# A change to a kernel

A Trainium2 kernel in raw Bass. Each change is traced through the code before it is run; then its result is given, and at the end why.

## The inputs

From the reference program:

~~~python
D_MODEL = 2048
BATCH = 1
SEQ = 256
DEPTH = 1
PLE_DIM = 256
MIX_WIDTH = D_MODEL
HG_KEY = 128
HG_VAL = 128
HG_WIDTH = MIX_WIDTH // 2
HG_HEADS = HG_WIDTH // HG_KEY
ATT_HEAD_DIM = 128
ATT_WIDTH = MIX_WIDTH - HG_WIDTH
ATT_HEADS = ATT_WIDTH // ATT_HEAD_DIM
DILATED_BRANCHES = ((128, 1), (512, 4), (2048, 16))
ATT_BLOCK = 128
CHUNK = 64
D_FF = 5632
CONV_WIDTH = 3
EPS = 1e-6
IN_SIZES = (HG_WIDTH, HG_WIDTH, HG_WIDTH, HG_WIDTH, ATT_WIDTH, ATT_WIDTH, ATT_WIDTH)
IN_COLS = sum(IN_SIZES)
Q_BLOCK = 128
MIX_WIDTH_2 = D_MODEL
DIFF_HEADS = 4
DIFF_QK_DIM = 128
DIFF_V_DIM = 2 * DIFF_QK_DIM
DIFF_WIDTH = DIFF_HEADS * DIFF_V_DIM
GMLP_CHUNK = 128
GMLP_GROUPS = 8
GMLP_GROUP_DIM = 128
GMLP_WIDTH = GMLP_GROUPS * GMLP_GROUP_DIM
IN_DIM = 3 * DIFF_HEADS * 2 * DIFF_QK_DIM // 2 * 2 // 2 * 1 + 0
IN_DIM = 2 * (DIFF_HEADS * 2 * DIFF_QK_DIM) + DIFF_WIDTH + 2 * GMLP_WIDTH
NUM_BUCKETS = 32
MAX_DISTANCE = 128
FFN_HIDDEN = ((8 * D_MODEL // 3 + 255) // 256) * 256
def setup_inputs(seed=0):
    out = dict(first_inputs(seed))
    for name, value in second_inputs(seed + 1).items():
        if name != "x":
            out[name + "_2"] = value
    return out
def setup_inputs(seed=0):
    import zlib
    import numpy as np
    out = dict(_drawn_inputs(seed))
    spreads = {}
    factors = {'conv_b': 2.922,
     'ffn_norm_g_2': 2.906,
     'lambda_q1_2': 5.532,
     'lambda_k2_2': 64.0,
     'subln_g_2': 3.622,
     'gmlp_ln_g_2': 5.632,
     'gmlp_ln_b_2': 23.254,
     'gmlp_b_2': 4.703}
    for name, (base, spread) in spreads.items():
        noise = np.random.default_rng([zlib.crc32(name.encode()), seed]).standard_normal(out[name].shape)
        drawn = base * np.exp(spread * noise) if base else spread * noise
        out[name] = __import__('jax').numpy.asarray(drawn.astype(out[name].dtype))
    for name, factor in factors.items():
        out[name] = (out[name] * factor).astype(out[name].dtype)
    return out
~~~

## The kernel

This version passes the check below. Parts that the changes do not touch are left out, as marked.

~~~python
import itertools
from contextlib import ExitStack
import concourse.bass as bass
import numpy as np
from concourse import mybir
ALU = mybir.AluOpType
ACT = mybir.ActivationFunctionType
AX = mybir.AxisListType
F32 = mybir.dt.float32
F32R = mybir.dt.float32r
U32 = mybir.dt.uint32
P = 128
S = 256
# ... lines 14 to 31 left out
HALVES = {"out1": 10, "down1": 36, "down1b": 38, "pg1": 40, "out2": 54, "down2": 80, "down2b": 80, "pg2": 80}
# ... lines 33 to 35 left out
H_AFTER = {"out1": "up", "down1": "pg1", "pg1": "in2", "out2": "glu", "down2": "pg2", "pg2": "out"}
# ... lines 37 to 41 left out
SEVEN = {"down2": (3, 5, 7, 9, 11, 13, 15, 17), "down2b": (3, 5, 7, 9, 11, 13, 15, 17)}
SEVEN_BEFORE = {"down2": 0, "down2b": 8}
# ... lines 44 to 51 left out
PHASES = [("in1", 7, 8, 4), ("out1", 2, 8, 4), ("pe1", 1, 2, 1), ("up", 11, 8, 4), ("down1", 1, 22, 11),
          ("down1b", 1, 22, 11), ("pe2", 1, 2, 1), ("pg1", 2, 8, 4), ("in2", 5, 8, 4), ("out2", 2, 8, 4),
          ("glu", 11, 8, 4), ("down2", 1, 22, 11), ("down2b", 1, 22, 11), ("pg2", 2, 8, 4)]
OUT_PIECES = [(0, 0, 1024), (0, 1024, 1024), (1, 0, 512), (1, 512, 512), (1, 1024, 512)]
FIRST_HALVES = 5
RAW = 4
# ... lines 58 to 74 left out
def stream_plan():
    plan, chunk, group, used = {}, 0, 0, [0] * RAW
    last = [None] * RAW
    for name, iters, body, per in PHASES:
        uses = [len(range(s, body, RAW)) for s in range(RAW)]
        back = [[RAW] * body for _ in range(2)]
        for i in range(iters):
            for j in range(body):
                c = chunk + i * body + j
# ... lines 84 to 86 left out
        plan[name] = dict(iters=iters, body=body, per=per, chunk=chunk, group=group,
                          used=list(used), uses=uses, back=back)
        chunk += iters * body
        group += 2 * IN1_ROWS if name == "in1" else 0
        used = [u + iters * n for u, n in zip(used, uses)]
    return plan
def two_blocks_program(nc: bass.Bass, t: dict, out: bass.AP):
    plan = stream_plan()
    ctx = ExitStack()
    with ctx:
# ... lines 97 to 99 left out
        def sem(name):
            if name not in sems:
                sems[name] = ctx.enter_context(nc.semaphore(name))
            return sems[name]
# ... lines 104 to 125 left out
        with nc.sbuf_tensor("ff_r", [P, 16 * S], F32R) as ff_r:
# ... lines 127 to 146 left out
        at = 0
# ... lines 148 to 210 left out
        sums_high = {"down2": xa_r[:, 0:1536], "down2b": ff_r[:, 0:1536]}
        form_slots = {"down2": [xw(1536 + 1024 * n, 1024) for n in range(2)], "down2b": [ffw(1536 + 1024 * n, 1024) for n in range(2)]}
        form_factors = {"down2": [xa_r[:, 1536 + 1024 * n:1536 + 1024 * (n + 1)] for n in range(2)],
                        "down2b": [ff_r[:, 1536 + 1024 * n:1536 + 1024 * (n + 1)] for n in range(2)]}
        first_product = {"down2": xw(3584, 512), "down2b": ffw(3584, 512)}
        product_sums = {ph: [form_slots[ph][0][:, 0:512], form_slots[ph][0][:, 512:1024]] for ph in SEVEN}
# ... lines 217 to 267 left out
        def chunk_no(ph, i, j):
            return plan[ph]["chunk"] + i * plan[ph]["body"] + j
        def seven_no(ph, c):
            return SEVEN_BEFORE[ph] + SEVEN[ph].index(c)
        def tile_step(first):
            return FORM_STEP if 4 * FORM_TILES[0] <= first < 4 * FORM_TILES[-1] else 1
        def landed_count(ph, j):
            return (plan[ph]["used"][j % RAW] + j // RAW + 1) * 16
        def iterations(eng, ph, body, peel=0, unroll=False, tail=0):
            n = plan[ph]["iters"]
# ... lines 278 to 294 left out
        def _(sp):
            def weight(w, k0, nk, c0, n, step=1):
                return w.rearrange("(k p) n -> p k n", p=P)[:, k0:k0 + step * (nk - 1) + 1:step, bass.ds(c0, n)]
            def load(ph, i, j, src, peeled=True):
                pl = plan[ph]
                s = j % RAW
                c = chunk_no(ph, i, j)
# ... lines 302 to 307 left out
            def columns(ph, mats, width, kts=KT, at=None, order=None, peel=0, column=None, after=None):
                def body(i):
                    for j in range(plan[ph]["body"]):
# ... lines 311 to 378 left out
                    at={1: both(put_queries(0), put_queries(2)), 2: both(take_queries(0), take_queries(2)),
                        5: both(put_queries(1), put_queries(3)), 6: both(take_queries(1), take_queries(3))},
                    column=lambda i: 1024 * IN1_ORDER[i], after=lambda i: store_bias() if i == 0 else None)
            def load_row(name, src):
                sp.dma_start(gain_row[name], src.broadcast_to([P, D])).then_inc(sem("gain_row_landed"), 16)
            def load_down_row(i):
                sp.wait_ge(sem("up_low"), plan["up"]["iters"])
                load_row("down1", t["ln_ffn_post"])
            def load_final_row(i):
                if i == 0:
                    sp.wait_ge(sem("chunks_multiplied"), plan["pg2"]["chunk"])
                    load_row("out", t["final_norm_g_2"].rearrange("(o d) -> o d", o=1))
            def put_p(n):
                sp.wait_ge(sem("p_turned"), n)
                sp.dma_start(p_dram, p_turned[n - 1]).then_inc(sem("p_landed"), 16)
            def take_p(n):
                sp.wait_ge(sem("p_landed"), 96 * n - 64)
                for j in range(4):
                    column = bass.AP(p_dram.tensor, p_dram.offset + P * j, [[512, 32], [32 * 512, 4], [1, P]])
                    sp.dma_start(block_rows(p_in[n - 1], j), column).then_inc(sem("p_landed"), 16)
            def load_p(n, src):
                sp.dma_start(p_in[n - 1].rearrange("p (a d) -> p a d", a=2), src).then_inc(sem("p_landed"), 16)
            def load_second_p(i):
                sp.wait_ge(sem("up_product"), plan["up"]["iters"])
                sp.wait_ge(sem("p_landed"), 96)
                load_p(2, t["p_2"][0, 0].rearrange("(a p) d -> p a d", p=P))
            def put_away(ph):
                no = int(ph[-1])
                sp.wait_ge(sem("pe_read"), 4 * no)
                sp.dma_start(embeds_dram[no - 1], pe_out[ph]).then_inc(sem("pe_stored"), 16)
            def spread_bias(i):
                sp.wait_ge(sem("bias_stored"), 16)
                rows = bias_dram[:, 0:S + P - 1].rearrange("h (o c) -> h o c", o=1).broadcast_to([4, P, S + P - 1])
                sp.dma_start(skewed_dram[:, :, 0:S + P - 1], rows).then_inc(sem("bias_stored"), 16)
            def take_back(ph):
                no = int(ph[-1])
                sp.wait_ge(sem("pe_stored"), 16 * no)
                sp.dma_start(pe_back[ph], embeds_dram[no - 1]).then_inc(sem("pe_loaded"), 16)
            def take_first(i):
                sp.wait_ge(sem("chunks_multiplied"), plan["down1"]["chunk"])
                take_back("pe1")
            def take_second():
                sp.wait_ge(sem("h_ready"), H_READY["pg2"] + 4)
                sp.wait_ge(sem("chunks_multiplied"), plan["pg2"]["chunk"])
                take_back("pe2")
            def put_blocks(n):
                sp.wait_ge(sem("blocks_turned"), n + BEFORE_GLU)
                sp.dma_start(turned_dram, block_turned).then_inc(sem("blocks_stored"), 16)
            def take_blocks(n):
                sp.wait_ge(sem("blocks_stored"), n * 16 + 16 * BEFORE_GLU)
                for j in range(4):
                    sp.dma_start(block_rows(staged, j), block_column(turned_dram, j)).then_inc(sem("blocks_loaded"), 16)
            def put_up_blocks(i, gr):
                sp.wait_ge(sem("blocks_turned"), i * 2 + (gr + 1 + IN1_TURNS))
                sp.dma_start(up_turned_dram, up_block_turned).then_inc(sem("blocks_stored"), 16)
            def take_up_blocks(i, gr):
                sp.wait_ge(sem("blocks_stored"), i * 32 + (16 * gr + 16 + 16 * IN1_TURNS))
                for j in range(4):
                    sp.dma_start(block_rows(up_staged, j), block_column(up_turned_dram, j)).then_inc(sem("blocks_loaded"), 16)
            def paired(ph, w, c0, at):
                for j in range(plan[ph]["body"]):
# ... lines 440 to 446 stand in the diff
                sp.wait_ge(sem("forms_low"), e)
                sp.dma_start(forms_dram[:, first:first + 1024] if isinstance(e, int) else forms_dram[:, bass.ds(first, 1024)],
                             forms[:, :].bitcast(F32)).then_inc(sem("forms_stored"), 16)
# ... lines 450 to 456 stand in the diff
                    sp.wait_ge(sem("turned"), TURNED["up"] + 4)
                    sp.wait_ge(sem("rows_squared"), ROWS_SQUARED["up"] + 4)
                    for n in range(3):
                        sp.dma_start(h_dram[n], h_parts[n]).then_inc(sem(f"h_put{min(n, 1)}"), 16)
                else:
                    take_up_blocks(i - 1, 1)
            def take_h(i):
                sp.wait_ge(sem("up_summed1"), plan["up"]["iters"])
                for n in range(3):
                    sp.dma_start(h_parts[n], h_dram[n]).then_inc(sem("h_back"), 16)
            def earlier(f):
                return lambda i: None if isinstance(i, int) and i == 0 else f(i)
            def h_block_dram(ph, q):
                return turned_dram if (ph, q) in (("pg1", 3), ("pg2", 3)) else up_turned_dram
            def put_h_blocks(ph, q):
                n = h_block_no(ph, q)
                sp.wait_ge(sem("blocks_turned"), n + 1)
                sp.wait_ge(sem("blocks_loaded"), 64 * (n - ((ph, q) in (("pg1", 3), ("pg2", 3)))))
                sp.dma_start(h_block_dram(ph, q), h_turned[ph][q]).then_inc(sem("blocks_stored"), 16)
            def take_h_blocks(ph, q):
                sp.wait_ge(sem("blocks_stored"), 16 * (h_block_no(ph, q) + 1))
                if ph == "pg1":
                    sp.wait_ge(sem("blocks_loaded"), 64 * h_block_no(ph, q))
                elif (ph, q) == ("pg2", 3):
                    pass
                elif q and ph != "glu":
                    sp.wait_ge(sem("factor_ready"), FACTOR[ph] + q)
                elif q >= 2:
                    sp.wait_ge(sem("factor_ready"), FACTOR[ph] + q - 1)
                for j in range(4):
                    sp.dma_start(block_rows(h_staged[ph][q], j), block_column(h_block_dram(ph, q), j)) \
                        .then_inc(sem("last_blocks_loaded" if (ph, q) == ("pg2", 3) else "blocks_loaded"), 16)
            def at_step(n, f):
                return lambda i: f() if isinstance(i, int) and i == n else None
            sp.wait_ge(sem("attended"), 1)
            load_p(1, t["p"][0, 0].rearrange("(a p) d -> p a d", p=P))
            load_row("out1", t["ln_mix_post"])
            columns("out1", [(t["w_out"][0], 0), (t["w_out"][0], 512)], 1024, order=OUT_ORDER,
                    at={7: lambda i: put_p(1) if i == 0 else None, 0: lambda i: take_p(1) if i == 1 else None})
            embedding("pe1", t["w_pe"][0])
            columns("up", [(t["w_up"][0], 0), (t["w_up"][0], FF)], 512, peel=2,
                    at={1: earlier(lambda i: put_up_blocks(i - 1, 0)), 2: earlier(lambda i: take_up_blocks(i - 1, 0)),
                        5: earlier(lambda i: put_up_blocks(i - 1, 1)), 6: put_h},
                    after=lambda i: put_away("pe1") if isinstance(i, int) and i == 0 else None)
            w = t["w_down"][0]
            columns("down1", [(w, 0), (w, 512)], 1024, kts=FT,
                    at={1: lambda i: put_up_blocks(plan["up"]["iters"] - 1, 0), 2: lambda i: take_up_blocks(plan["up"]["iters"] - 1, 0),
                        5: lambda i: put_up_blocks(plan["up"]["iters"] - 1, 1), 6: lambda i: take_up_blocks(plan["up"]["iters"] - 1, 1),
                        9: take_h, 11: load_second_p, 13: load_down_row, 14: take_first,
                        19: lambda i: put_p(2), 20: lambda i: take_p(2)})
            columns("down1b", [(w, 1024), (w, 1536)], 1024, kts=FT, at={6: spread_bias})
            embedding("pe2", t["pl_w_up_2"][0])
            columns("pg1", [(t["w_pg"][0], 0), (t["w_pg"][0], 512)], 1024,
                    peel=1,
                    at={4: at_step(0, lambda: put_h_blocks("pg1", 2)),
                        5: lambda i: put_h_blocks("in2", 0) if i else (take_h_blocks("pg1", 2), put_h_blocks("pg1", 3)),
                        6: lambda i: take_h_blocks("in2", 0) if i else take_h_blocks("pg1", 3),
                        7: lambda i: put_h_blocks("in2", 1) if i else put_away("pe2")})
            sp.wait_ge(sem("pe_stored"), 32)
            sp.wait_ge(sem("bias_stored"), 32)
            for hd in range(4):
# ... lines 518 to 521 left out
                .then_inc(sem("bs_landed"), 16)
            sp.wait_ge(sem("mixed_squared"), 16)
            for n, name in enumerate(["gmlp_ln_g_2", "gmlp_ln_b_2"]):
                sp.dma_start(ln_rows[n], t[name].broadcast_to([P, 1024])).then_inc(sem("ln_rows_landed"), 16)
            def put_ws(i):
                if i == 1:
                    sp.wait_ge(sem("ws_turned"), 1)
                    sp.wait_ge(sem("blocks_loaded"), 64 * (h_block_no("in2", 3) + 1))
                    sp.dma_start(up_turned_dram, ws_turned).then_inc(sem("bias_stored"), 16)
            def take_ws(i):
                if i == 1:
                    sp.wait_ge(sem("bias_stored"), 48)
                    for j in range(4):
                        sp.dma_start(block_rows(ws_staged, j), block_column(up_turned_dram, j)).then_inc(sem("bias_landed"), 16)
            def put_maps(n):
                def put(i):
                    if i == 1 + n // 2:
                        sp.wait_ge(sem("blocks_turned"), BEFORE_MAPS + n + 1)
                        sp.wait_ge(sem("blocks_loaded"), 64 * (BEFORE_MAPS + n))
                        sp.dma_start(turned_dram, map_turned).then_inc(sem("blocks_stored"), 16)
                return put
            def take_maps(n):
                def take(i):
                    if i == 1 + n // 2:
                        sp.wait_ge(sem("blocks_stored"), 16 * (BEFORE_MAPS + n + 1))
                        for j in range(4):
                            sp.dma_start(block_rows(map_blocks[n], j), block_column(turned_dram, j)).then_inc(sem("blocks_loaded"), 16)
                return take
            columns("in2", [(t["w_in_2"][0], 0), (t["w_in_2"][0], 512)], 1024, peel=5,
                    at={0: at_step(0, lambda: take_h_blocks("in2", 1)), 1: put_maps(2), 2: both(take_maps(2), put_ws),
                        3: both(at_step(0, lambda: put_h_blocks("in2", 2)), take_ws),
                        4: both(at_step(0, lambda: take_h_blocks("in2", 2)), put_maps(0)),
                        5: both(take_maps(0), put_maps(3)),
                        6: lambda i: (at_step(0, lambda: put_h_blocks("in2", 3))(i), put_maps(1)(i), take_maps(3)(i)),
                        7: both(at_step(0, lambda: take_h_blocks("in2", 3)), take_maps(1))},
                    column=lambda i: 1024 * IN2_ORDER[i])
            def put_units(gr):
                n = BEFORE_UNITS + gr
                sp.wait_ge(sem("blocks_turned"), n + 1)
                sp.wait_ge(sem("blocks_loaded"), 64 * n)
                sp.dma_start(turned_dram, map_turned).then_inc(sem("blocks_stored"), 16)
            def take_units(gr):
                sp.wait_ge(sem("blocks_stored"), 16 * (BEFORE_UNITS + gr + 1))
                for j in range(4):
                    sp.dma_start(block_rows(unit_blocks[gr], j), block_column(turned_dram, j)).then_inc(sem("blocks_loaded"), 16)
            columns("out2", [(t["w_out_2"][0], 0), (t["w_out_2"][0], 512)], 1024, peel=2,
                    at={1: at_step(0, lambda: put_units(0)), 2: at_step(0, lambda: take_units(0)),
                        4: at_step(1, lambda: put_h_blocks("glu", 0)),
                        5: lambda i: put_units(1) if i == 0 else take_h_blocks("glu", 0),
                        6: lambda i: take_units(1) if i == 0 else put_h_blocks("glu", 1),
                        7: at_step(1, lambda: take_h_blocks("glu", 1))})
            def glu_fifth(i):
                if isinstance(i, int) and i == 0:
                    take_h_blocks("glu", 2)
                elif not isinstance(i, int) or i >= 3:
                    put_forms(i - 2)
            columns("glu", [(t["ffn_w1_2"][0], 0), (t["ffn_w3_2"][0], 0)], 512, peel=3,
                    at={4: at_step(0, lambda: put_h_blocks("glu", 2)), 5: glu_fifth,
                        6: lambda i: put_h_blocks("glu", 3) if isinstance(i, int) and i == 0 else put_blocks(i),
                        7: lambda i: take_h_blocks("glu", 3) if isinstance(i, int) and i == 0 else take_blocks(i)})
            w = t["ffn_w2_2"][0]
# ... lines 583 to 589 stand in the diff
                        6: at_step(0, lambda: take_h_blocks("pg2", 3)), 7: load_final_row})
            for no, (a, c0, n) in enumerate(OUT_PIECES):
                sp.wait_ge(sem("out_rows_too"), no + 1)
                sp.dma_start(out[0, a * P:(a + 1) * P, c0:c0 + n], final_rows[:, a, c0:c0 + n]).then_inc(sem("out_stored"), 16)
            sp.wait_ge(sem("out_stored"), 16 * (len(OUT_PIECES) + 1))
        ATT_SCALE = float(P) ** -0.5
        def bank(n, k=1):
            return ps[:, n:n + k, :].rearrange("p b c -> p (b c)")
        def sum_at(name, a, n):
            return tok[:, NORMS[name] + 4 * a + n:NORMS[name] + 4 * a + n + 1]
        def halves(gr):
            return ps[:, 4 * gr:4 * gr + 4, :]
        def block_half(ap, m, u):
            return ap.rearrange("p n (b u m) -> p n b u m", u=2, m=m)[:, :, :, u, :]
        def of_half(ap, a):
            return ap.rearrange("p (n a t) -> p n a t", a=2, t=P)[:, :, a, :]
        def level_half(l, a):
            return e_ring[l % 2][:, 1024 * a:1024 * (a + 1)].rearrange("p (n t) -> p n t", t=P)
        def later_queries(l, n):
            m = 64 >> (l - 1)
            first = e_ring[l % 2][:, n * P + m:(n + 1) * P]
            return bass.AP(first.tensor, first.offset, [list(first.ap[0]), [1024 - m, 2], [2 * m, 64 // m], [1, m]])
        def x_bank(q):
            return 4 + 2 * (q % 2)
        @block.gpsimd
        def _(pool):
            n_pool = [0]
            def then(ins):
                n_pool[0] += 1
                ins.then_inc(sem("pool_order"), 1)
                pool.wait_ge(sem("pool_order"), n_pool[0])
            then(pool.memset(ident[:, :], 0.0))
            pool.affine_select(out=ident[:, :], in_=ident[:, :], compare_op=ALU.not_equal, fill=1.0,
                               base=0, pattern=[[-1, P]], channel_multiplier=1).then_inc(sem("ident_ready"), 1)
            then(pool.memset(mirror, 0.0))
            pool.affine_select(out=mirror, in_=mirror, compare_op=ALU.not_equal, fill=1.0,
                               base=1 - P, pattern=[[1, P]], channel_multiplier=1).then_inc(sem("ident_ready"), 1)
            pool.memset(ones[:, :], 1.0).then_inc(sem("const_ready"), 1)
            pool.memset(eps[:, :], EPS).then_inc(sem("const_ready"), 1)
            pool.wait_ge(sem("rb_landed"), 16)
            for b, a, e in bucket_runs():
                last = pool.tensor_copy(bias_row[0:4, a:e], rb_in[0:4, b:b + 1].broadcast_to([4, e - a]))
            last.then_inc(sem("bias_row_ready"), 1)
            for l in range(7):
                m = 64 >> l
                for a in range(2):
                    half = level_mask[:, l, a, :].rearrange("p (b m) -> p b m", m=m)
                    then(pool.memset(half, 1.0))
                    then(pool.affine_select(out=half, in_=half, compare_op=ALU.is_ge, fill=0.0, base=-m * a,
                                            pattern=[[-2 * m, 64 // m], [0, m]], channel_multiplier=1))
                    then(pool.affine_select(out=half, in_=half, compare_op=ALU.is_ge, fill=0.0, base=m * a + m - 1,
                                            pattern=[[2 * m, 64 // m], [0, m]], channel_multiplier=-1))
            then(pool.memset(reset, 1.0))
            then(pool.memset(reset.rearrange("p (c t) -> p c t", t=CHUNK)[:, :, 0:1], 0.0))
            pool.wait_ge(sem("modulo_ready"), 2)
            then(pool.memset(count, 1.0))
            then(pool.affine_select(out=count[:, 0:P], in_=count[:, 0:P], compare_op=ALU.is_ge, fill=0.0,
                                    base=1 - P, pattern=[[1, P]], channel_multiplier=1))
            for b in range(3):
                then(pool.tensor_tensor(count[:, b * P:(b + 1) * P], count[:, b * P:(b + 1) * P],
                                        modulo if b else mirrored_modulo, ALU.add))
# ... lines 651 to 677 left out
            def glu_lows(i):
# ... lines 679 to 685 left out
                last.then_inc(sem("glu_low"), 1)
# ... lines 687 to 695 left out
        def _(act):
            A = nc.scalar.activation
            def high(ph, i, j):
                pl = plan[ph]
# ... lines 700 to 702 left out
                c = chunk_no(ph, i, j)
                act.wait_ge(sem(f"raw_landed{s}"), (i * pl["uses"][s] + (pl["used"][s] + j // RAW + 1)) * 16)
                if c >= SPLIT if isinstance(c, int) else True:
                    act.wait_ge(sem("chunks_multiplied"), c - SPLIT + 1)
                seven = ph in SEVEN and i == 0 and j in SEVEN[ph]
# ... lines 708 to 713 left out
            def high_halves(ph, i, j):
                pl = plan[ph]
                c = chunk_no(ph, i, j)
                act.wait_ge(sem(f"raw_landed{j % RAW}"), (i * pl["uses"][j % RAW] + (pl["used"][j % RAW] + j // RAW + 1)) * 16)
                if c >= SPLIT:
                    act.wait_ge(sem("chunks_multiplied"), c - SPLIT + 1)
# ... lines 720 to 728 left out
            def mixed_square(name, n, gr, chunks, half):
# ... lines 730 to 735 left out
                act.wait_ge(sem("chunks_multiplied"), chunks)
# ... lines 737 to 770 left out
            def stream(ph, at=None, peel=0, unroll=False, tail=0, started=False, late=False):
                at = at or {}
                last = ph == NPH[-1]
                final = (plan[ph]["iters"] - 1, plan[ph]["body"] - 1)
                def body(i):
                    for j in range(plan[ph]["body"]):
                        if not (last and i == plan[ph]["iters"] - 1 and j + SPLIT >= plan[ph]["body"]) \
# ... lines 778 to 847 left out
            def rows(no, dst, gr, f):
                act.wait_ge(sem("chunks_multiplied"), 8 * IN1_ROWS + 4 * no + 4)
# ... lines 850 to 860 left out
            def query_evacuation(no):
                act.wait_ge(sem("chunks_multiplied"), 8 * IN1_ROWS + 4 * no + 4)
# ... lines 863 to 931 left out
            def done(ph, i, j):
                return chunk_no(ph, i, j) + 1
# ... lines 934 to 938 left out
            def embed_group(ph, n):
# ... lines 940 to 942 left out
                else:
                    act.wait_ge(sem("chunks_multiplied"), chunk_no(ph, 0, n // 2) + 1)
# ... lines 945 to 970 left out
            def up_evacuation(i, gr):
                act.wait_ge(sem("chunks_multiplied"), done("up", i, 4 * gr + 3))
# ... lines 973 to 1001 left out
            def silu_gate(i):
                act.wait_ge(sem("chunks_multiplied"), done("glu", i, 6 if in_turn("glu", i) else 3))
# ... lines 1004 to 1041 left out
            ups = plan["up"]["iters"]
# ... lines 1043 to 1065 left out
            def sigmoid(ph, n):
                act.wait_ge(sem("chunks_multiplied"), done(ph, n // 2, 6 + n if in_turn(ph, n // 2) else 4 * (n % 2) + 3))
# ... lines 1068 to 1081 left out
            def map_evacuation(n):
                act.wait_ge(sem("chunks_multiplied"), done("in2", n // 2, 6 + n if n < 2 else 4 * (n % 2) + 3))
# ... lines 1084 to 1089 left out
            def unit_gelu(gr):
                act.wait_ge(sem("chunks_multiplied"), done("in2", 4, 4 * gr + 3))
# ... lines 1092 to 1102 left out
            def gate_gelu(gr):
                act.wait_ge(sem("chunks_multiplied"), done("in2", 2, 4 * gr + 3))
# ... lines 1105 to 1109 left out
            def diff_values(gr):
                act.wait_ge(sem("chunks_multiplied"), done("in2", 3, 4 * gr + 3))
# ... lines 1112 to 1170 left out
                0: steps({0: lambda: factor_high(0), 1: lambda: row_squares("glu", 1)}),
                2: steps({1: lambda: staged_high("glu", 0)}),
                3: steps({0: lambda: factor_high(1)}),
                4: steps({1: lambda: staged_high("glu", 1)}),
                7: steps({0: lambda: row_squares("glu", 0), 1: lambda: row_squares("glu", 2)})})
# ... lines 1176 to 1179 left out
            glus = plan["glu"]["iters"]
            def copy_first_product(ph):
                act.wait_ge(sem("chunks_multiplied"), chunk_no(ph, 0, SEVEN[ph][-1]) + 1)
                A(first_product[ph], bank(4), ACT.Copy).then_inc(sem("first_product"), 1)
            stream("down2", unroll=True, at={
                2: lambda i: glu_high(glus - 1),
                SEVEN["down2"][-1]: lambda i: copy_first_product("down2")})
            stream("down2b", unroll=True, at={
                4: lambda i: staged_high("pg2", 0),
                12: lambda i: staged_high("pg2", 1),
                SEVEN["down2b"][-1]: lambda i: copy_first_product("down2b")})
# ... lines 1191 to 1195 left out
                1: steps({0: lambda: staged_high("pg2", 2)}),
                3: steps({0: last_staged_high, 1: lambda: sigmoid("pg2", 2)}),
                4: steps({1: lambda: row_squares("out", 2)}),
                6: steps({0: lambda: sigmoid("pg2", 0)}),
                7: steps({0: lambda: (sigmoid("pg2", 1), row_squares("out", 0))})})
            act.wait_ge(sem("h_ready"), H_READY["out"] + 2)
            def last_sigmoid(a):
                A(sigmoids["pg2"][1][:, 512 * a:512 * (a + 1)], bank(2 + a), ACT.Sigmoid).then_inc(sem("last_sigmoid"), 1)
# ... lines 1204 to 1217 left out
            act.wait_ge(sem("chunks_multiplied"), done("pg2", 1, 7))
# ... lines 1219 to 1226 left out
        def _(pe):
# ... lines 1228 to 1264 left out
            def group_free(ph, i, gr):
# ... lines 1266 to 1282 left out
                elif ph == "down1":
                    pe.wait_ge(sem("up_rows"), plan["up"]["iters"] * 2 + (gr - 1))
                elif ph == "glu" and isinstance(i, int) and i == 0:
                    pe.wait_ge(sem("h_ready"), H_READY["glu"] + 3 + gr)
                elif ph in ("glu", "down2"):
                    n = plan["glu"]["iters"] if ph == "down2" else i
# ... lines 1289 to 1291 left out
                elif ph == "down2b":
# ... lines 1293 to 1307 left out
            def last_chunks(x, gr, i, j0):
# ... lines 1309 to 1317 left out
                pe.wait_ge(sem("w_lo_ready"), chunk_no(NPH[-1], i, j0 + 1) + 1)
                part_of(j0 + 1, 0, 2, 2).then_inc(sem("half_multiplied"), 1)
                part_of(j0, 1, 0, 4).then_inc(sem("chunks_multiplied"), 1)
                part_of(j0 + 1, 1, 0, 4).then_inc(sem("chunks_multiplied"), 1)
            def stream(ph, x, ready=None, order=None, at=None, middle=None, tail=0, peel=0, unroll=False, inside=None):
                pl = plan[ph]
                per = pl["per"]
                name, base = ready
                def body(i):
                    for j in range(pl["body"]):
# ... lines 1328 to 1339 left out
                        else:
                            pe.wait_ge(sem("w_lo_ready"), chunk_no(ph, i, j) + 1)
# ... lines 1342 to 1346 left out
                        if opening:
# ... lines 1348 to 1358 left out
                            last.then_inc(sem("chunks_multiplied"), 1)
                            continue
                        if ph == NPH[-1] and i == pl["iters"] - 1 and j >= pl["body"] - 2:
# ... lines 1362 to 1384 left out
                        last.then_inc(sem("chunks_multiplied"), 1)
# ... lines 1386 to 1390 left out
            def eight_products(ph, j, hi, lo):
# ... lines 1392 to 1394 left out
                for a in range(2):
                    for n, k in enumerate(range(first, first + 4 * tile_step(first), tile_step(first))):
                        x, c = g[:, k, :], slice(n * 512, (n + 1) * 512)
                        last = three(2 * gr + a, x[:, a * P:(a + 1) * P], x[:, S + a * P:S + (a + 1) * P], hi[:, c], lo[:, c],
                                     first == 0 and n == 0, j == plan[ph]["body"] - 1 and n == 3)
                return last
            def seven_products(ph, j, hi, lo):
                no, n = seven_no(ph, j), SEVEN[ph].index(j)
                begin, end = n == 0, j == SEVEN[ph][-1]
# ... lines 1404 to 1419 left out
            def landed_forms(ph, n):
                before = len(range(n % 2, len(SEVEN["down2"]), 2)) if ph == "down2b" else 0
                return 16 * (before + n // 2 + 1)
            def paired(ph, name):
                for j in range(plan[ph]["body"]):
                    pe.wait_ge(sem(name), (j // 2 if j in SEVEN[ph] else (EIGHT[j][1] + 3 * tile_step(EIGHT[j][1])) // 4) + 1)
                    pe.wait_ge(sem("w_lo_ready"), chunk_no(ph, 0, j) + 1)
                    products = seven_products if j in SEVEN[ph] else eight_products
                    products(ph, j, w_hi[j % SPLIT][:, :], w_lo[j % SPLIT][:, :]).then_inc(sem("chunks_multiplied"), 1)
            def embedding(ph, after, turned):
                no = int(ph[-1])
                pe.wait_ge(sem("p_ready"), no)
                for j in range(2):
                    pe.wait_ge(sem("w_lo_ready"), chunk_no(ph, 0, j) + 1)
# ... lines 1434 to 1448 left out
                    last.then_inc(sem("chunks_multiplied"), 1)
# ... lines 1450 to 1645 left out
            paired("down2", "glu_low")
            paired("down2b", "glu_low")
            stream("pg2", xa, ("factor_ready", FACTOR["pg2"]), unroll=True)
        @block.vector
        def _(dve):
# ... lines 1651 to 1656 left out
            def low(ph, i, j):
                pl = plan[ph]
                if j >= pl["body"]:
                    i, j = i + 1, j - pl["body"]
                dve.wait_ge(sem("w_hi_ready"), chunk_no(ph, i, j) + 1)
                V.tensor_tensor(w_lo[j % SPLIT][:, :], raw[j % RAW][:, :], w_hi[j % SPLIT][:, :].bitcast(F32),
                                ALU.subtract).then_inc(sem("w_lo_ready"), 1)
            def low_halves(ph, i, j, no):
# ... lines 1665 to 1668 left out
                dve.wait_ge(sem("w_hi_ready"), chunk_no(ph, i, j) + 1)
# ... lines 1670 to 1757 left out
            def stream(ph, evac=None, peel=0, at=None, unroll=False, tail=0, started=False, before=None, early=False):
                pl = plan[ph]
# ... lines 1760 to 1762 left out
                def skipped(i, j):
                    late = {"out1": 1, "down1b": 1}.get(ph, 0)
                    return isinstance(i, int) and (i == pl["iters"] - 1 and j >= pl["body"] - late
# ... lines 1766 to 1768 left out
                def body(i):
                    for j in range(pl["body"]):
# ... lines 1771 to 1773 left out
                        if early and q == per - 1:
                            dve.wait_ge(sem("chunks_multiplied"), chunk_no(ph, i, j) + 1)
                            evac(i, gr)
                        if not (last and i == pl["iters"] - 1 and j + SPLIT >= pl["body"]):
                            if last and (i, j + SPLIT) == (pl["iters"] - 1, pl["body"] - 1):
# ... lines 1779 to 1783 left out
                        if evac and not early and q == per - 1 and not (last and (i, j) == (pl["iters"] - 1, pl["body"] - 1)):
                            dve.wait_ge(sem("chunks_multiplied"), chunk_no(ph, i, j) + 1)
# ... lines 1786 to 1891 left out
            def late_queries():
                dve.wait_ge(sem("chunks_multiplied"), 16)
# ... lines 1894 to 2131 left out
            ups = plan["up"]["iters"]
# ... lines 2133 to 2273 left out
                   at={0: steps({0: lambda: factor_low(0)}), 2: steps({0: lambda: factor_product(1), 1: lambda: staged_low("glu", 0)}),
                       3: steps({0: lambda: factor_low(1)}), 4: steps({1: lambda: staged_low("glu", 1)}),
                       6: lambda i: turn_h("glu", 2 * i), 7: lambda i: turn_h("glu", 2 * i + 1)})
            def glu_product(i, gr):
                if gr == 0:
                    return
                dve.wait_ge(sem("glu_gate_ready"), i + 1)
                dve.wait_ge(sem("blocks_turned"), i + BEFORE_GLU)
                for a in range(2):
                    last = V.scalar_tensor_tensor(glu_rows[:, a, :], bank(2 + a), tok[:, NORMS["glu"] + 12 + a:NORMS["glu"] + 13 + a],
                                                  glu_gate[:, a, :], ALU.mult, ALU.mult)
                last.then_inc(sem("glu_product"), 1)
                dve.wait_ge(sem("glu_product"), i + 1)
                if not (isinstance(i, int) and i == 0):
                    dve.wait_ge(sem("glu_low"), i)
                dve.wait_ge(sem("blocks_stored"), i * 16 + 16 * BEFORE_GLU)
                for a in range(2):
                    last = V.transpose(block_columns(block_turned, a), glu_rows[:, a, :].rearrange("p (k j c) -> p k j c", k=4, c=32))
                last.then_inc(sem("blocks_turned"), 1)
            stream("glu", glu_product, peel=1,
                   at={0: first(lambda: row_sums("glu")), 1: first(lambda: (norm_scale("glu"), staged_low("glu", 2))),
                       3: first(lambda: staged_low("glu", 3))})
            def early_sums(ph, c):
                no = seven_no(ph, c)
                dve.wait_ge(sem(f"raw_landed{c % RAW}"), landed_count(ph, c))
                n = SEVEN[ph].index(c)
                dve.wait_ge(sem("chunks_multiplied"), chunk_no(ph, 0, c - 4) + 1 if n >= 2 else plan[ph]["chunk"])
                blocks = raw[c % RAW][:, :].rearrange("p (k b n) -> p b k n", k=2, b=2)
                V.tensor_tensor(sums[no % 2][:, 0:1024].rearrange("p (k n) -> p k n", k=2), blocks[:, 1],
                                raw[c % RAW][:, 0:1024].rearrange("p (k n) -> p k n", k=2), ALU.subtract).then_inc(sem("sums"), 1)
            def late_sums(ph, c):
                no, r, t_ = seven_no(ph, c), raw[c % RAW], sums[seven_no(ph, c) % 2]
                dve.wait_ge(sem("sums"), 3 * no + 1)
                V.tensor_tensor(r[:, 512:1024], r[:, 1536:2048], t_[:, 0:512], ALU.subtract).then_inc(sem("sums"), 1)
                dve.wait_ge(sem("sums"), 3 * no + 2)
                V.tensor_tensor(t_[:, 1024:1536], r[:, 1024:1536], r[:, 512:1024], ALU.subtract).then_inc(sem("sums"), 1)
            def low_sums(ph, c):
                no = seven_no(ph, c)
                dve.wait_ge(sem("sums_high"), no + 1)
                V.tensor_tensor(sums_low[no % 2], sums[no % 2], sums_high[ph].bitcast(F32), ALU.subtract).then_inc(sem("sums_low"), 1)
            def block_of(n, a):
                return h_rows[:, a, 512 * n:512 * (n + 1)]
            def merge_products(ph, n):
                dve.wait_ge(sem("first_product"), 1 + n // 2)
                u, u3 = product_sums[ph]
                V.tensor_tensor(block_of(n, 0), block_of(n, 0), first_product[ph], ALU.add)
                then(V.tensor_tensor(u, first_product[ph], bank(6), ALU.add))
                V.tensor_tensor(u3, u, bank(7), ALU.add)
                then(V.tensor_tensor(u, u, bank(5), ALU.add))
            def add_group(n, gr):
                hq = row_quad(h_rows, n + gr)
                V.tensor_tensor(hq, hq, halves_of(bank(2 * gr, 2)), ALU.add).then_inc(sem("h_ready"), 1)
            def first_group(ph, n):
                then(V.tensor_tensor(block_of(n, 1), block_of(n, 1), product_sums[ph][1], ALU.add))
                add_group(n, 0)
            def second_group(ph, n):
                u, u3 = product_sums[ph]
                V.tensor_tensor(block_of(n + 1, 0), block_of(n + 1, 0), u, ALU.add)
                V.tensor_tensor(u3, u3, bank(5), ALU.add).then_inc(sem("products_read"), 1)
                dve.wait_ge(sem("products_read"), 1 + n // 2)
                then(V.tensor_tensor(block_of(n + 1, 1), block_of(n + 1, 1), u3, ALU.add))
            def paired(ph, n, at):
                done_at = SEVEN[ph][-1]
                for j in range(plan[ph]["body"]):
# ... lines 2338 to 2348 stand in the diff
                        early_sums(ph, j + 4)
                    if j == done_at:
                        merge_products(ph, n)
                    if j == done_at + 1:
                        first_group(ph, n)
                    if j in at:
                        at[j]()
                    if j == done_at + 2:
                        second_group(ph, n)
            paired("down2", 0, {19: lambda: turn_h("pg2", 0), 21: lambda: early_sums("down2b", SEVEN["down2b"][0])})
            paired("down2b", 2, {4: lambda: staged_low("pg2", 0), 6: lambda: turn_h("pg2", 1), 12: lambda: staged_low("pg2", 1),
                                 19: lambda: turn_h("pg2", 2), 21: lambda: turn_h("pg2", 3)})
            def final_gain(n):
                dve.wait_ge(sem("h_ready"), H_READY["out"] + n + 1)
                if n == 0:
                    dve.wait_ge(sem("gain_row_landed"), 16 * GAIN_ROW_NO["out"])
                gain = gain_row["out"][:, 512 * n:512 * (n + 1)].rearrange("p (o c) -> p o c", o=1).broadcast_to([P, 2, 512])
                return V.tensor_tensor(row_quad(final_rows, n), row_quad(h_rows, n), gain, ALU.mult)
            stream("pg2", lambda i, gr: gate("pg2", 2 * i + gr) if (i, gr) != (1, 1) else None,
                   at={0: steps({1: lambda: final_gain(0)}), 1: steps({0: lambda: staged_low("pg2", 2)}), 2: steps({1: lambda: final_gain(1)}),
                       3: steps({0: lambda: staged_low("pg2", 3)}), 6: steps({1: lambda: final_gain(2)})}, unroll=True)
            at = NORMS["out"]
            for a in range(2):
                dve.wait_ge(sem("last_sigmoid"), a + 1)
                g3 = sigmoids["pg2"][1][:, 512 * a:512 * (a + 1)]
                then(V.tensor_tensor(g3, g3, pe_rows["pe2"][3][:, 512 * a:512 * (a + 1)], ALU.mult))
                hq = row_quad(h_rows, 3)[:, a, :]
                V.tensor_tensor(hq, hq, g3, ALU.add).then_inc(sem("last_added"), 1)
                dve.wait_ge(sem("last_added"), a + 1)
                V.tensor_tensor(row_quad(final_rows, 3)[:, a, :], hq, gain_row["out"][:, 1536:2048], ALU.mult)\
                    .then_inc(sem("final_gained"), 1)
                dve.wait_ge(sem("rows_squared"), ROWS_SQUARED["out"] + 3)
                dve.wait_ge(sem("last_squared"), a + 1)
                V.tensor_reduce(tok[:, at + 8 + a:at + 9 + a], tok[:, at + 4 * a:at + 4 * a + 4], AX.X, ALU.add)\
                    .then_inc(sem("tokens_summed"), 1)
                dve.wait_ge(sem("tokens_rooted"), NORM_NO["out"] + a)
                dve.wait_ge(sem("final_gained"), a + 1)
                V.reciprocal(tok[:, at + 12 + a:at + 13 + a], tok[:, at + 10 + a:at + 11 + a]).then_inc(sem("out_scale_ready"), 1)
                dve.wait_ge(sem("out_scale_ready"), a + 1)
                for half, c0, n in OUT_PIECES:
                    if half == a:
                        o = final_rows[:, a, c0:c0 + n]
                        V.tensor_scalar(o, o, tok[:, at + 12 + a:at + 13 + a], None, ALU.mult).then_inc(sem("out_rows_too"), 1)
_INS = ["x", "p", "ln_mix_pre", "w_in", "lb_logits", "hgrn_norm", "w_out", "ln_mix_post", "ln_ffn_pre", "w_up", "conv_w",
        "conv_b", "w_down", "ln_ffn_post", "w_pe", "w_pg", "p_2", "w_in_2", "w_out_2", "attn_norm_g_2", "ffn_norm_g_2",
        "final_norm_g_2", "lambda_q1_2", "lambda_k1_2", "lambda_q2_2", "lambda_k2_2", "subln_g_2", "rel_bias_2",
        "gmlp_ln_g_2", "gmlp_ln_b_2", "gmlp_ws_2", "gmlp_b_2", "ffn_w1_2", "ffn_w3_2", "ffn_w2_2", "pl_w_up_2",
        "pl_w_gate_2"]
def kernel(**inputs):
    import numpy as _np
    import concourse.bacc as _bacc
    from concourse import mybir as _mybir
    from concourse.bass_utils import run_bass_kernel_spmd as _run
    nc = _bacc.Bacc("TRN2", target_bir_lowering=False, num_devices=1, dynamic_dma_scratch_size=1024)
    arrays, args = {}, {}
    for name in _INS:
        a = _np.ascontiguousarray(inputs[name])
        arrays[f"in_{name}_dram"] = a
        args[name] = nc.dram_tensor(f"in_{name}_dram", a.shape, _mybir.dt.from_np(a.dtype), kind="ExternalInput").ap()
    out = nc.dram_tensor("out_0_dram", (1, S, D), _mybir.dt.float32, kind="ExternalOutput").ap()
    two_blocks_program(nc, args, out)
    r = _run(nc, [arrays], core_ids=[0])
    return r.results[0]["out_0_dram"]
~~~

## The check

Each version is built for the chip and then run in the instruction-level simulator with its race detector on. The run must end, and the outputs must be finite and agree with the reference within bounds. A version can fail by a data race, a semaphore race, a deadlock, NaN or inf, wrong values, a read of memory that it has not written, or a refusal by the build. The simulator fills memory that was never written with NaN and refuses most reads of bytes that still belong to an earlier tile. The race detector takes semaphore waits and drains, with what follows from them, as order. Queue order serves between TensorE's matmuls and transposes, except in the row-tile case below; on another engine it does not order a compute instruction's write after an earlier compute instruction's read, whatever the distance. It also counts as data races, when nothing orders them, two engines on one PSUM bank and 32-partition quadrant, reads included; two matmuls from different row tiles of one tiling mode into one bank and quadrant; and two Pool instructions in which different Q7 cores both read or both write the same 16 partitions, the cores being counted from each operand's start partition. A wait on an engine's compute instruction covers its earlier compute instructions. Most reads of SBUF or PSUM bytes last written under another tensor's name are refused, padding included.

## Change 1, to the kernel above

~~~diff
--- before.py
+++ after.py
@@ -440,7 +440,7 @@
                     if j in at:
                         at[j]()
                     load(ph, 0, j, weight(w, 2 * j - 1, 2, c0, 1024, FORM_STEP) if j in SEVEN[ph] else weight(w, EIGHT[j][1], 4, c0 + 512 * EIGHT[j][0], 512, tile_step(EIGHT[j][1])))
-                    if j - 2 in SEVEN[ph]:
+                    if j - 2 in SEVEN[ph] and (ph == "down2" or j >= SEVEN[ph][2]):
                         take_forms(ph, j - 2)
             def put_forms(e):
                 first = (e - 1) * 1024
@@ -450,7 +450,10 @@
             def take_forms(ph, c):
                 n, first = SEVEN[ph].index(c), (c // 2 - 1) * 1024
                 sp.wait_ge(sem("forms_stored"), 16 * (c // 2))
-                sp.wait_ge(sem("chunks_multiplied"), chunk_no(ph, 0, c - 4) + 1 if n >= 2 else plan[ph]["chunk"])
+                sp.wait_ge(sem("chunks_multiplied"), chunk_no(ph, 0, c - 4) + 1 if n >= 2 else plan["down2"]["chunk"])
+                if ph == "down2b" and n < 2:
+                    sp.wait_ge(sem("glu_low"), plan["glu"]["iters"])
+                    sp.wait_ge(sem("chunks_multiplied"), chunk_no("down2", 0, SEVEN["down2"][n - 2]) + 1)
                 sp.dma_start(form_factors[ph][n % 2].bitcast(F32), forms_dram[:, first:first + 1024]).then_inc(sem(f"forms_landed{n % 2}"), 16)
             def put_h(i):
                 if isinstance(i, int) and i == 0:
@@ -583,7 +586,8 @@
             paired("down2", w, 0,
                    at={6: lambda: put_blocks(plan["glu"]["iters"]), 7: lambda: take_blocks(plan["glu"]["iters"])})
             paired("down2b", w, 1024,
-                   at={4: lambda: (put_h_blocks("pg2", 0), take_h_blocks("pg2", 0)), 13: lambda: (put_h_blocks("pg2", 1), take_h_blocks("pg2", 1))})
+                   at={0: lambda: take_forms("down2b", SEVEN["down2b"][0]), 2: lambda: take_forms("down2b", SEVEN["down2b"][1]),
+                       4: lambda: (put_h_blocks("pg2", 0), take_h_blocks("pg2", 0)), 13: lambda: (put_h_blocks("pg2", 1), take_h_blocks("pg2", 1))})
             columns("pg2", [(t["pl_w_gate_2"][0], 0), (t["pl_w_gate_2"][0], 512)], 1024, peel=2,
                     at={2: at_step(1, take_second), 4: at_step(0, lambda: (put_h_blocks("pg2", 2), take_h_blocks("pg2", 2))),
                         5: at_step(0, lambda: put_h_blocks("pg2", 3)),
@@ -2338,11 +2342,11 @@
                     if j == plan[ph]["body"] - 1:
                         dve.wait_ge(sem("chunks_multiplied"), chunk_no(ph, 0, plan[ph]["body"]))
                         add_group(n, 1)
-                    if j == 0 and ph == "down2":
-                        early_sums(ph, 3)
                     low(ph, 0, j + SPLIT)
                     if j + SPLIT in SEVEN[ph]:
                         low_sums(ph, j + SPLIT)
+                    if j == 0 and ph == "down2":
+                        early_sums(ph, 3)
                     if j + 3 in SEVEN[ph]:
                         late_sums(ph, j + 3)
                     if j + 4 in SEVEN[ph] and j:
~~~

### Trace

1. The hunks in order.
 - Hunk 1, SP `paired`: the automatic `take_forms(ph, j - 2)` in down2b is kept only for `j >= SEVEN[ph][2]`.
 - Hunk 2, `take_forms`: the first two takes wait for down2's starting chunk. In down2b they also wait for `glu_low` and one down2 chunk. The destination is `form_factors`, the semaphore `forms_landed{n%2}`.
 - Hunk 3: `at` entries 0 and 2 of down2b call `take_forms` for `SEVEN["down2b"][0]` and `[1]`.
 - Hunk 4, DVE `paired`: down2's `early_sums(ph, 3)` moves after `low` and `low_sums`.

2. Hunk 4. At j=0, `low(ph, 0, SPLIT)` needs `w_hi_ready` for chunk SPLIT. ScalarE's `high` waits for chunk 0 to be multiplied, and PE chunk 0 needs `glu_low` and its own `w_lo_ready`, neither of which comes from `early_sums(3)`. Could `low_sums` run at j=0 before the early sums it needs? That requires SPLIT=3. However, `low_sums(j + SPLIT)` already precedes `late_sums(j + 3)`, whose results it needs through `sums_high`, so SPLIT is below 3. As 1 and 2 are not in SEVEN, nothing runs there at j=0. `late_sums(3)` follows at the same j and still finds `sums` ≥ 1 after `early_sums`. The move closes.

3. Hunk 2, indices. For n=0, `SEVEN["down2"][-2]` is 15; for n=1, `[-1]` is 17. Down2's last takes into the two semaphores are c=15 (n=6, `forms_landed0`) and c=17 (n=7, `forms_landed1`). PE passes those landing waits before multiplying 15 and 17. Each first down2b take therefore starts with its semaphore settled at 64. SP has issued all down2 loads by then, so no cycle forms.

4. The early destination is `ff_r[:, 1536:3584]`. Does anything still use it in the tail of down2? Down2's own forms, sums and product sums lie in `xa_r` and `xw` (`form_slots["down2"]`, `first_product["down2"]`). Other views of `ff_r` are in lines left out, so nothing is claimed about them. The added `glu_low` wait orders the take after the glu work that precedes that count.

5. Hunks 1 and 3 together, by hand, with SEVEN = (3, 5, 7, ..., 17):
 - j=0: `at[0]` takes c=3 (n=0, slot 0).
 - j=2: `at[2]` takes c=5 (n=1, slot 1).
 - j=5: 3 is in SEVEN, but 5 >= 7 is false, so this is skipped.
 - j=7: 5 is in SEVEN and 7 >= 7 holds, so `take_forms("down2b", 5)` runs again.
 - j=9: c=7 (n=2); j=11: c=9 (n=3); and so on to j=19: c=17.
 
 The threshold compares j rather than j-2. c=5 is thus fetched twice, giving nine takes instead of eight.

6. Is the second c=5 take ordered after the first? Both write `ff_r[:, 2560:3584]`. For n=1 the waits are `forms_stored` 32, `chunks_multiplied` for down2's start, `glu_low`, and down2 chunk 17. All were satisfied at j=2, and none mentions `forms_landed1`. The load between them concerns the reuse of raw slot 3, and PE's wait for slot 1 comes only at chunk 5. The Trainium skill's DMA page states that two DMAs on one queue are not ordered in their writes; only the completion semaphore gives that order. By the waits in `take_forms` alone, two DMA writes to the same SBUF bytes stay unordered. Equal data does not supply an order.

7. Is the second take ordered against PE's reads? `landed_forms("down2b", 1)` gives before = 4 and 16*(4+0+1) = 80. The first take moves `forms_landed1` from 64 to 80. PE may pass and read slot 1 in chunk 5 while the repeated DMA writes it. The repeated take waits for no down2b chunk, so PE's read is not known to have ended either.

8. Semaphore effect. The repeat adds 16. For c=9 PE waits for 16*(4+1+1) = 96, which the repeat can fill before c=9's own DMA (now ending at 112) has landed. Later odd-slot waits are one DMA short, so chunk 9 can read slot 1 during its refill. Slot 0 has no repeat: 80, 96, 112 and 128 match n=0, 2, 4, 6.

9. Can it hang? The counts on `forms_landed1` only run ahead and the repeated take's waits are all reachable, so nothing stops.

10. Ranking: the certain fault is the duplicate c=5 transfer at j=7, an unordered write over PE's operand. The extra increment on `forms_landed1` comes from the same cause and leaves PE's later odd-slot waits one DMA short. The duplicate write comes up first, so a data race is the forecast.

Verdict before the run: it fails with a data race (chance of passing: 4 in 100).

### Result

The version failed with a data race.

~~~text
RaceCondition: Single-core race (core 0)
READ(ff_r) without proper synchronization with prior op WRITE(ff_r) that updates forms_landed1 to 96, but this READ only waited on forms_landed1 >= 80. The prior op is SDMA packets on HWDGE queue of SP (qSPDynamicHW) engines 0,1,2,3,4,5,6,7,8,9,10,11,12,13,14,15 (#750 on engine 0).
Prior Instruction I-1103 :  SP DMACopy wait:S[chunks_multiplied]>=386 out=[dt.float32@ff_r_set+2560:[[4096, 128], [1, 1024]]] in=[dt.float32@form_rows_set+1024:[[8192, 128], [1, 1024]]] queue=qSPDynamicHW mode=Copy oob_is_err=True cce_op=AluOpType.bypass single_packet=False ant_dge_precooked=True  update:S[forms_landed1]+=16
Current Instruction I-10492 :  PE Matmult wait:S[forms_landed1]>=80 out=[dt.float32@ps_set+3072:[[4096, 128], [1, 512]]] in=[dt.float32r@w_hi1_set+512:[[2048, 128], [1, 512]], dt.float32r@ff_r_set+2688:[[4096, 128], [1, 128]]] start_tensor_calc=False stop_tensor_calc=False tile_size=(128, 128) tile_position=(0, 0) 
~~~

## Trying a fix

Steps 5 and 7 found it. I-1103 is the repeated c=5 take at j=7, raising forms_landed1 to 96; I-10492 is PE's read of that ff_r slot, waiting only for 80. The threshold in `paired` must compare j - 2, so that c=5 is taken once.

~~~diff
--- before.py
+++ after.py
@@ -441,5 +441,5 @@
                         at[j]()
                     load(ph, 0, j, weight(w, 2 * j - 1, 2, c0, 1024, FORM_STEP) if j in SEVEN[ph] else weight(w, EIGHT[j][1], 4, c0 + 512 * EIGHT[j][0], 512, tile_step(EIGHT[j][1])))
-                    if j - 2 in SEVEN[ph] and (ph == "down2" or j >= SEVEN[ph][2]):
+                    if j - 2 in SEVEN[ph] and (ph == "down2" or j - 2 >= SEVEN[ph][2]):
                         take_forms(ph, j - 2)
             def put_forms(e):
~~~

In down2b the `at` entries take c=3 and c=5, and the automatic takes start at j=9 with c=7. That makes eight takes, and `forms_landed1` reaches 80, 96, 112 and 128, as PE expects. The early takes and their waits stay as the change wrote them. The remaining risk is a left-out use of `ff_r` or of the sums in down2b that the first fault hid; it looks small. Chance of passing: 90 in 100.

The patched version passed the check.

By the corrected guard each form is taken once in down2b, and the check finds no race. The patch cures the fault and gives up nothing of the change, since the early takes of c=3 and c=5 stay. The moved `early_sums` and the waits added in `take_forms` were not run alone, so neither is proven separately. The forecast's doubt about `ff_r` rested on left-out lines. The patched version was not run on a chip.

## Why change 1 failed

The message names the missing order. A read and a write of the same bytes must be ordered one way or the other: here PE's read waited only for 80 and not for the repeat's 96, and the repeat did not wait for PE's read. Equal data replaces neither wait. Before the change the automatic take ran once for each c, so each landing count stood for one form, and from the third take on the wait for chunk c-4 kept a refill behind PE's reads of its slot.

The repeat copies the same forms, so that overwrite alone may leave the values equal. But chunk 9's wait can pass on the repeat while its own forms are still landing. The Trainium skill's DMA page says that such a shared semaphore can let stale bytes be read, so a chip can be harmed (not run).

The trace in hindsight. Step 5 decided it by running the guard at j=5 and j=7; steps 7 and 8 then gave the counts correctly, and the message confirms step 7's.

Step 6 has a false detail: "The load between them concerns the reuse of raw slot 3". Six loads, j=2 to 7, stand between the two takes; only 3 and 7 use slot 3. Their waits inside `load` are left out. Step 10's "The duplicate write comes up first" is loose: the pair reported is the repeat against PE's read, which step 7 had traced.

Step 3 relies on a landing wait inside `seven_products`, whose lines are left out. The patched version settles the doubts about hunk 4 and the early destination under this check. The semaphore fault of step 8 is absent there, since the repeat is gone.

To carry over. When some DMAs of a loop are hoisted by hand, list which item each remaining trip issues and count them against the consumer's waits; where the item is the trip minus an offset, a guard must compare the item, or the trip with the offset added to the threshold.
